# A change to a kernel

A Trainium2 kernel in raw Bass. Each change is traced through the code before it is run; then its result is given, and at the end why.

## The inputs

From the reference program:

~~~python
D_MODEL = 1024
BATCH = 1
SEQ = 256
DEPTH = 1
LRU_WIDTH = D_MODEL // 4
LRU_BLOCKS = 4
LRU_BLOCK_W = LRU_WIDTH // LRU_BLOCKS
LRU_CONV = 4
LRU_C = 8.0
GLA_HEADS = 4
GLA_DV = (D_MODEL // 4) // GLA_HEADS
GLA_DK = GLA_DV // 2
GLA_GATE_RANK = 16
GLA_TAU = 16.0
GLA_CHUNK = 64
MOBA_HEADS = 8
MOBA_DH = (D_MODEL // 2) // MOBA_HEADS
MOBA_BLOCK = 256
MOBA_TOPK = 3
MOBA_Q_CHUNK = 128
REL_BUCKETS = 32
REL_MAX_DIST = 128
D_FF = -(-8 * D_MODEL // (3 * 256)) * 256
GLA_QK_W = GLA_HEADS * GLA_DK
GLA_V_W = GLA_HEADS * GLA_DV
MOBA_W = MOBA_HEADS * MOBA_DH
D_MIX = LRU_WIDTH + GLA_V_W + MOBA_W
IN_SPLITS = (LRU_WIDTH, LRU_WIDTH, GLA_QK_W, GLA_QK_W, GLA_V_W, GLA_GATE_RANK, GLA_V_W, MOBA_W, MOBA_W, MOBA_W)
D_IN = sum(IN_SPLITS)
RMS_EPS = 1e-6
NEG_INF = -1e30
DEPTH_2 = 2
CHUNK = 64
N_A = DEPTH_2 // 2
N_B = DEPTH_2 - N_A
CONV_WIDTH = 3
N_HEADS = 16
HEAD_DIM = D_MODEL // N_HEADS
D_FF_2 = -(-8 * D_MODEL // (3 * 256)) * 256
Q_BLOCK = 128
N_MOD = 6
def setup_inputs(seed=0):
    out = dict(first_inputs(seed))
    for name, value in second_inputs(seed + 1).items():
        if name != "x":
            out[name + "_2"] = value
    return out
def setup_inputs(seed=0):
    import zlib
    import numpy as np
    out = dict(_drawn_inputs(seed))
    spreads = {}
    factors = {'post_mix_norm': 3.05,
     'pre_ffn_norm': 3.246,
     'post_ffn_norm': 4.436,
     'lru_ba': 64.0,
     'lru_bx': 44.181,
     'gla_gate_b': 8.0,
     'gla_norm': 3.808,
     'w_ada_kv_2': 3.003,
     'b_ada_kv_2': 8.0,
     'w_k_2': 4.225,
     'w_f_2': 8.0,
     'b_f_2': 6.888,
     'attn_w_q_2': 4.186}
    for name, (base, spread) in spreads.items():
        noise = np.random.default_rng([zlib.crc32(name.encode()), seed]).standard_normal(out[name].shape)
        drawn = base * np.exp(spread * noise) if base else spread * noise
        out[name] = __import__('jax').numpy.asarray(drawn.astype(out[name].dtype))
    for name, factor in factors.items():
        out[name] = (out[name] * factor).astype(out[name].dtype)
    return out
~~~

## The kernel

This version passes the check below. Parts that the changes do not touch are left out, as marked.

~~~python
import itertools
import math
import numpy as np
import concourse.bass as bass
from concourse import mybir
from concourse.alu_op_type import AluOpType as ALU
F32 = mybir.dt.float32
F32R = mybir.dt.float32r
BF16 = mybir.dt.bfloat16
ACT = mybir.ActivationFunctionType
AX = mybir.AxisListType
P = 128
S = 256
NT = S // P
D = 1024
KB = D // P
DFF = 2816
COLS = 256
TURNS = DFF // COLS
SLOT = KB * COLS
NRAW, NHL, NADA = 4, 4, 2
RMS_EPS, LN_EPS = 1e-6, 1e-5
DEEPNORM_ALPHA = 4.0 ** 0.25
# ... lines 24 to 27 left out
CHUNK = 64
# ... lines 29 to 33 left out
MIX, FFN0, CONV, FFN1, FOXKV, FOXQ, FFN2 = range(7)
# ... lines 35 to 42 left out
def half_uses():
# ... lines 44 to 47 left out
    last, half_of, free_by, side = {}, {}, {}, 0
    for use in uses:
# ... lines 50 to 57 left out
    for stage, ffn in ((CONV, 1), (FOXKV, 2)):
# ... lines 59 to 63 left out
        self.nc, self.made = nc, {}
# ... lines 65 to 85 left out
def weight_slots(t):
# ... lines 87 to 90 left out
    for name, at, more in mixer:
# ... lines 92 to 95 left out
    def ffn(n, w_gate, w_up, w_down, places):
        order = [("gate", 0), ("up", 0), ("gate", 1), ("up", 1), ("down", 0)]
        for turn in range(2, TURNS - 2):
# ... lines 99 to 101 left out
        for kind, turn in order:
            source = t_source(w_down, turn * COLS) if kind == "down" else f_source(w_gate if kind == "gate" else w_up, turn * COLS)
# ... lines 104 to 118 left out
    for name, source in fox:
# ... lines 120 to 122 left out
CHUNKS, PARTS = 14, 4
# ... lines 124 to 127 left out
    places, before, last = [], [], {}
# ... lines 129 to 133 left out
        last[place] = q
# ... lines 135 to 141 left out
class Core:
    def __init__(self, nc, t):
        self.nc, self.t, self.sig = nc, t, Signals(nc)
# ... lines 145 to 148 left out
        self.hi = sb("hi", [P, NHL, SLOT], F32R)
        self.lo = sb("lo", [P, NHL, SLOT], F32R)
        self.x_res = sb("x_res", [P, NT, D])
        self.xs_a = sb("xs_a", [P, KB, 2, S], F32R)
# ... lines 153 to 159 left out
        self.ps = nc.alloc_psum_tensor("ps", [P, 8, 512], F32)
# ... lines 161 to 165 left out
        self.norm_cols = sb("norm_cols", [P, NT, 6])
# ... lines 167 to 172 left out
        self.stats = small[:, 4:16]
        self.pairs = self.half[:, :, :, :].rearrange("p a b n -> p (a b n)").rearrange("p (a b n) -> p a b n", a=4, b=2)
        self.c_row = view(work, 0, D)
        self.scr = [view(work, 4 * D + n * D, D) for n in range(2)]
        self.row_gain = [view(work, 8 * D + n * D, D) for n in range(3)]
        self.x_of = (self.xs_a, self.xs_a, self.xs_b)
# ... lines 179 to 202 left out
        self.at = {name: n for n, (name, _, _) in enumerate(self.slots)}
        self.landings, self.before = [], []
        seen, last = [0] * NRAW, [None] * NRAW
# ... lines 206 to 218 left out
    def chunk(self, n):
        at = slice(n * KB, (n + 1) * KB)
# ... lines 221 to 223 left out
    def tokens_out(self, base):
        return [self.ps[:, base + 2 * tb:base + 2 * tb + 2, :].rearrange("p a n -> p (a n)") for tb in range(NT)]
    def modulation(self, stage, k):
        if stage == MIX:
            return self.col("pre_mix_norm", k), None
        if stage == FFN0:
            return self.col("pre_ffn_norm", k), None
        if stage == CONV:
            return self.acol(1, k), self.acol(0, k)
# ... lines 233 to 241 stand in the diff
TURN_BANK = {MIX: 4, FFN0: 0, CONV: 0, FFN1: 0, FOXKV: 0, FOXQ: 0, FFN2: 0}
# ... lines 243 to 248 stand in the diff
    sp, sig, t = c.nc.sync, c.sig, c.t
    def load(n):
        name, source, place = c.slots[n]
        if c.before[n] is not None:
            sp.wait_ge(sig("w_lo"), c.before[n] + 1)
        dst = c.raw[:, place, :].rearrange("p (k n) -> p k n", k=source.shape[1])
        if source.shape[1] * source.shape[2] < SLOT:
            dst = c.raw[:, place, :].rearrange("p (k n) -> p k n", k=KB)[:, :, 0:source.shape[2]]
        sp.dma_start(dst, source).then_inc(sig(f"w_landed{place}"), 16)
    x_view = t["x"].rearrange("a (t p) n -> p (a t) n", p=P)
    for tb in range(NT):
        sp.dma_start(c.x_res[:, tb, :], x_view[:, tb, :]).then_inc(sig(f"x_landed{tb}"), 16)
    load(0)
    sp.dma_start(c.b_f, t["b_f_2"].rearrange("(h a) -> h a", a=1)).then_inc(sig("gate_landed"), 16)
    for n in range(1, c.at["up0.0"]):
# ... lines 264 to 266 left out
    for n in range(c.at["up0.0"], c.at["up2.0"]):
# ... lines 268 to 270 left out
    for n in range(c.at["up2.0"], len(c.slots)):
        load(n)
    out = t["out"].rearrange("a (t p) n -> p (a t) n", p=P)
    for tb in range(NT):
        for side in range(2):
            part = slice(side * 512, side * 512 + 512)
            sp.wait_ge(sig("out_ok"), 2 * tb + side + 1)
            sp.dma_start(out[:, tb, part], c.x_res[:, tb, part]).then_inc(sig("out_stored"), 16)
    sp.wait_ge(sig("out_stored"), 32 * NT)
def tensor_program(c):
    pe, sig, ps, at = c.nc.tensor, c.sig, c.ps, c.at
    hi, lo, xs_a, xs_b = c.hi, c.lo, c.xs_a, c.xs_b
    def f_slot(name, bank, xs, blocks=2):
# ... lines 284 to 286 left out
        for b in range(blocks):
            out = ps[:, bank + b, :]
            for k in range(KB):
                w = slice(k * COLS + b * P, k * COLS + b * P + P)
                if k:
                    pe.matmul(out[:, 0:S], lo[:, h, w], xs[:, k, 0, :], start=False, stop=False)
                last = pe.matmul(out, hi[:, h, w], xs[:, k, :, :].rearrange("p a n -> p (a n)"), start=(k == 0), stop=(k == KB - 1))
                if not k:
                    pe.matmul(out[:, 0:S], lo[:, h, w], xs[:, k, 0, :], start=False, stop=False)
        last.then_inc(sig("w_used"), 1)
    def f_half(name, bank, xs, tb, blocks=2, stage=None):
        s = at[name]
        h, tok = s % NHL, slice(tb * P, tb * P + P)
        pe.wait_ge(sig("w_lo"), s + 1)
        for b in range(blocks):
            out = ps[:, bank + b, :].rearrange("p (a n) -> p a n", a=2)
            for k in range(KB):
                w = slice(k * COLS + b * P, k * COLS + b * P + P)
                if stage is not None and b == 0 and k % 2 == 0:
                    pe.wait_ge(sig("take_lo"), 4 * (2 * stage + tb) + k // 2 + 1)
                pe.matmul(out[:, :, tok], hi[:, h, w], xs[:, k, :, tok], start=(tb == 0 and k == 0), stop=False, skip_group_check=True)
                if tb == NT - 1:
                    last = pe.matmul(out[:, 0, :], lo[:, h, w], xs[:, k, 0, :], start=False, stop=(k == KB - 1), skip_group_check=True)
        if tb == NT - 1:
            last.then_inc(sig("w_used"), 1)
    def t_half(name, base, xs, k0, tb, first, final):
# ... lines 313 to 328 stand in the diff
    def v_slot(name, bank, xs):
        s = at[name]
        h = s % NHL
        pe.wait_ge(sig("w_lo"), s + 1)
        for tb in range(NT):
            out, tok = ps[:, bank, tb * S:tb * S + S], slice(tb * P, tb * P + P)
            for k in range(KB):
                w = slice(k * COLS, k * COLS + COLS)
# ... lines 337 to 345 stand in the diff
            tr.then_inc(sig("turned"), 1)
    def head(tile, j):
        return tile[64 * (j % 2):64 * (j % 2) + 64, j // 2, :]
    def scores_of(j, q, k, first):
        for block, n in QUERY_BLOCKS:
            tb = block // P
            last = pe.matmul(ps[:, 4 + j, block:block + n], q[:, tb * P:tb * P + P], k[:, 0:n], start=first, stop=True, skip_group_check=True)
# ... lines 353 to 359 left out
    def weigh(probs_t, values, j0, group):
        pe.wait_ge(sig("probs_t"), group + 1)
        for j in range(4):
            out = ps[64 * (j % 2):64 * (j % 2) + 64, 4, (j // 2) * S:(j // 2) * S + S]
            v = slice(64 * (j0 + j), 64 * (j0 + j) + 64)
            pe.matmul(out, values[:, 0, v], probs_t[:, j, 0:S], start=True, stop=False, skip_group_check=True)
            last = pe.matmul(out[:, P:S], values[:, 1, v], probs_t[:, j, S:S + P], start=False, stop=True, skip_group_check=True)
        last.then_inc(sig("weighed"), 1)
# ... lines 368 to 375 stand in the diff
        f_half(names[2], banks[2], xs, 1)
    def gate(n, turn_):
        pe.wait_ge(sig("gate_sum"), n * TURNS + turn_)
        f_slot(f"gate{n}.{turn_}", gate_bank(turn_), c.x_of[n])
    def up(n, turn_):
        pe.wait_ge(sig("up_sum"), n * TURNS + turn_)
        f_slot(f"up{n}.{turn_}", 6, c.x_of[n])
# ... lines 383 to 385 left out
    def down(n, turn_):
        for tb in range(NT):
            down_half(n, turn_, tb)
    def feed_forward(n):
# ... lines 390 to 396 left out
        for turn_ in (TURNS - 2, TURNS - 1):
            gate(n, turn_)
# ... lines 399 to 406 stand in the diff
    pe.wait_ge(sig("f_sum"), SUM["g_lr"])
    f_slot("mq0", 0, xs_a)
# ... lines 409 to 438 left out
        last = pe.matmul(ps[:, n // 2, (n % 2) * S:(n % 2) * S + S], c.wab[:, n, :], c.xc[:, n % 2, :], start=True, stop=True)
# ... lines 440 to 455 left out
    for tb in range(NT):
        last = pe.transpose(ps[:, 6, tb * P:(tb + 1) * P], c.klast[:, tb * P:(tb + 1) * P], c.ident[:, :])
    last.then_inc(sig("klast_turned"), 1)
    pe.wait_ge(sig("klast_t"), 1)
    for n, (bank, to) in enumerate(((6, 0), (7, 0), (6, S))):
        rows = slice(64 * (n % 2), 64 * (n % 2) + 64)
        last = pe.matmul(ps[:, bank, to:to + S], c.klast_t[rows, n // 2, :], c.gv[rows, n // 2, :], start=True, stop=True)
# ... lines 463 to 467 left out
    first = True
    for hp in range(2):
        for n in range(1, 4):
            pe.matmul(ps[:, 4, hp * S + n * CHUNK:hp * S + (n + 1) * CHUNK], c.state[:, n - 1, hp * P:(hp + 1) * P],
                      c.qd[:, n * CHUNK:(n + 1) * CHUNK], start=first, stop=False, skip_group_check=True)
            first = False
    for h in range(4):
        for pr in range(2):
            last = pe.matmul(ps[64 * (h % 2):64 * (h % 2) + 64, 4, (h // 2) * S + pr * P:(h // 2) * S + (pr + 1) * P],
                             c.gv[:, pr, 64 * h:64 * h + 64], c.attn[:, 2 * h + pr, :], start=False, stop=True, skip_group_check=True)
# ... lines 478 to 482 left out
    t_half("w_out0", 0, xs_b, 0, 0, False, False)
    pe.wait_ge(sig("split_lo"), SPLIT["gla"])
# ... lines 485 to 504 stand in the diff
        if held:
            pe.wait_ge(sig("f_sum"), SUM[names[held[-1]]])
# ... lines 507 to 512 left out
    pe.wait_ge(sig("split_lo"), SPLIT["conv2"])
    t_half("conv_out2", 0, xs_b, 4, 0, False, False)
    pe.wait_ge(sig("split_lo"), SPLIT["conv3"])
# ... lines 516 to 542 stand in the diff
    pe.wait_ge(sig("take_lo"), 4 * (2 * FOXQ + 0) + 4)
    f_slot("zf", 0, xs_a, 1)
    pe.wait_ge(sig("take_lo"), 4 * (2 * FOXQ + 1) + 4)
    f_slot("k0", FOX_BANK["k0"], xs_a)
    pe.wait_ge(sig("f_sum"), SUM["zf"])
    f_slot("q0", FOX_BANK["q0"], xs_b)
    pe.wait_ge(sig("f_sum"), SUM["k0"])
    f_slot("q1", FOX_BANK["q1"], xs_b)
    def fox_scores(g):
        for n, j in enumerate(HEAD_ORDER):
# ... lines 553 to 556 left out
            bank = ps[:, 4 + j, :]
            pe.matmul(bank[:, 0:P + S], c.pick[:, 4 * g + j:4 * g + j + 1].to_broadcast([P, P]), c.minus_f[:, :],
                      start=True, stop=False, skip_group_check=True)
            pe.matmul(bank.rearrange("p (a n) -> p a n", a=2)[:, :, 0:P], c.ident16[:, :], c.mask16[:, None, :].to_broadcast([P, 2, P]),
                      start=False, stop=False, skip_group_check=True)
# ... lines 562 to 608 left out
    t_half("fo2", 0, xs_a, 4, 0, False, False)
    pe.wait_ge(sig("split_lo"), SPLIT["fox3"])
    t_half("fo3", 0, xs_a, 6, 0, False, True)
# ... lines 612 to 621 stand in the diff
    down_half(2, TURNS - 1, 0)
    for turn_ in range(TURNS - 3, TURNS):
        down_half(2, turn_, 1)
def scalar_program(c):
    act, sig, t, ps, at, half = c.nc.scalar, c.sig, c.t, c.ps, c.at, c.half
    xs = {"a": c.xs_a, "b": c.xs_b}
    steps = [0]
    def step(instruction):
        steps[0] += 1
        instruction.then_inc(sig("act_step"), 1)
        act.wait_ge(sig("act_step"), steps[0])
    def high(n):
        name, _, place = c.slots[n]
        act.wait_ge(sig(f"w_landed{place}"), c.landings[n])
        if n >= NHL:
            act.wait_ge(sig("w_used"), n - NHL + 1)
        act.activation(c.hi[:, n % NHL, :], c.raw[:, place, :], ACT.Copy).then_inc(sig("w_hi"), 1)
    def half_free(use):
        for name, value in HALF_FREE[use]:
            act.wait_ge(sig(name), value)
# ... lines 642 to 648 stand in the diff
                if shift is None:
                    made = act.activation(c.pairs[:, p, k, :], src, ACT.Copy, scale=scale)
                else:
                    made = act.activation(c.pairs[:, p, k, :], src, ACT.Identity, scale=scale, bias=shift)
            return made
# ... lines 654 to 669 stand in the diff
        act.activation(half[:, HALF_OF[name], :, :], ps[:, bank:bank + 2, S:2 * S], ACT.Copy, scale=scale).then_inc(sig("f_low"), 1)
    def f_low16(name, bank):
        half_free(("f_sum", name))
        act.wait_ge(sig("w_used"), at[name] + 1)
        act.activation(half[0:16, HALF_OF[name], 0, :], ps[0:16, bank, S:2 * S], ACT.Copy).then_inc(sig("f_low"), 1)
    def v_copy(name, bank, dst):
        act.wait_ge(sig("w_used"), at[name] + 1)
        act.activation(dst, ps[:, bank, :].rearrange("p (a n) -> p a n", a=NT), ACT.Copy).then_inc(sig("v_copied"), 1)
    def exps(probs, tile, group):
        neg, total = tile[:, 0:8], tile[:, 8:16]
        act.wait_ge(sig("neg_max"), group + 1)
        for j in range(4):
            for tb, (block, n) in enumerate(QUERY_BLOCKS):
                e = act.activation(probs[:, j, block:block + n], probs[:, j, block:block + n], ACT.Exp,
                                   bias=neg[:, tb * 4 + j:tb * 4 + j + 1], accum_out=total[:, tb * 4 + j:tb * 4 + j + 1])
# ... lines 685 to 692 left out
    def split_high(dst, k, source):
        act.activation(dst[:, k:k + 2, 0, :], source, ACT.Copy).then_inc(sig("split_hi"), 1)
    def weighed_high(dst, k, group):
        act.wait_ge(sig("weighed"), group + 1)
# ... lines 697 to 715 stand in the diff
        def gate_low(turn_):
            act.wait_ge(sig("w_used"), at[f"gate{n}.{turn_}"] + 1)
            if turn_:
                act.wait_ge(sig("gate_sum"), n * TURNS + turn_)
            bank = gate_bank(turn_)
            act.activation(half[:, 0, :, :], ps[:, bank:bank + 2, S:2 * S], ACT.Copy).then_inc(sig("gate_low"), 1)
# ... lines 722 to 724 left out
        def up_low(turn_):
            act.wait_ge(sig("w_used"), at[f"up{n}.{turn_}"] + 1)
# ... lines 727 to 794 left out
    step(act.activation(c.ee, c.ee, ACT.Exp, scale=-1.0))
# ... lines 796 to 811 left out
        last = act.activation(c.ri[:, n, :], ps[:, n // 2, (n % 2) * S:(n % 2) * S + S], ACT.Sigmoid,
                              bias=c.col("lru_ba" if n < 2 else "lru_bx", n % 2))
# ... lines 814 to 816 left out
    act.activation(c.sv[0], c.sv[0], ACT.Exp, scale=-1.0).then_inc(sig("lam_exp"), 1)
# ... lines 818 to 825 left out
    act.activation(c.e_neg, c.cum, ACT.Exp, scale=-1.0).then_inc(sig("gla_exp"), 1)
    last_cum = c.cum.rearrange("p (c n) -> p c n", n=CHUNK)[:, :, CHUNK - 1]
    for n in range(NCH):
        part = slice(n * CHUNK, (n + 1) * CHUNK)
        last = act.activation(c.e_last[:, part], c.cum[:, part], ACT.Exp, scale=-1.0, bias=c.cum[:, (n + 1) * CHUNK - 1:(n + 1) * CHUNK])
# ... lines 831 to 835 left out
    act.activation(c.klast_t, ps[:, 6, 0:S].rearrange("p (a n) -> p a n", a=NT), ACT.Copy).then_inc(sig("klast_t"), 1)
# ... lines 837 to 839 left out
        last = act.activation(c.tt[:, b, :], c.ri[:, b, :], ACT.Tanh, scale=c.sv[3][:, b:b + 1])
# ... lines 841 to 846 left out
    act.activation(c.osq, out_gla, ACT.Square).then_inc(sig("gla_sq"), 1)
# ... lines 848 to 850 left out
    act.activation(c.gelu, c.gelu, ACT.Sigmoid, scale=2.0 * math.sqrt(2.0 / math.pi)).then_inc(sig("gelu_sig"), 1)
# ... lines 852 to 859 left out
    high(at["gate0.0"])
    act.wait_ge(sig("split_lo"), SPLIT["gla"])
    rms_squares(0, 1, "w_out256")
    normed_squares(0, 1)
    high(at["up0.0"])
# ... lines 865 to 871 stand in the diff
    high(at["v0"])
    act.wait_ge(sig("mods"), 2)
    take(CONV, 0)
    rms_squares(1, 2, "down0.10")
    high(at["b0"])
    take(CONV, 1)
    high(at["c1"])
    n = at["c0"]
    for j in range(4):
        for m, kind in enumerate("cvb"):
# ... lines 882 to 887 left out
    high(at["gate1.0"])
    ln_squares(0, 0)
    high(at["up1.0"])
    act.wait_ge(sig("folded"), 1)
    take(FFN1, 0)
    high(at["gate1.1"])
# ... lines 894 to 908 left out
    act.wait_ge(sig("w_used"), at["down1.10"] + 1)
# ... lines 910 to 914 left out
    act.wait_ge(sig("w_used"), at["fv3"] + 1)
    act.activation(c.vN[:, 1, :], c.tokens_out(4)[1], ACT.Copy).then_inc(sig("fox_v_act"), 1)
    def fox_exps(g):
        neg, total = c.soft[:, 0:8], c.soft[:, 8:16]
# ... lines 919 to 936 left out
    step(act.activation(c.ef, c.ef, ACT.Exp, scale=-1.0))
# ... lines 938 to 942 left out
        last = act.activation(c.minus_f[0:16, block:block + n], c.ff[:, 0:n], ACT.Copy, scale=-1.0)
# ... lines 944 to 982 left out
def vector_program(c):
    dve, sig, ps, at, half = c.nc.vector, c.sig, c.ps, c.at, c.half
    xs = {"a": c.xs_a, "b": c.xs_b}
    steps = [0]
    muls = [0]
    def mark(instruction):
        steps[0] += 1
        instruction.then_inc(sig("dve_step"), 1)
    def settle():
        dve.wait_ge(sig("dve_step"), steps[0])
    def step(instruction):
        mark(instruction)
        settle()
    def low(n):
        h, place = n % NHL, c.slots[n][2]
        dve.wait_ge(sig("w_hi"), n + 1)
        dve.tensor_tensor(c.lo[:, h, :], c.raw[:, place, :], c.hi[:, h, :].bitcast(F32), ALU.subtract).then_inc(sig("w_lo"), 1)
    def half_free(use):
        for name, value in HALF_FREE[use]:
            dve.wait_ge(sig(name), value)
    def take(stage, tb):
        dst, tok = xs[TAKE_TO[stage]], slice(tb * P, tb * P + P)
        def scaled(p):
            for k in range(2):
                scale, shift = c.modulation(stage, 2 * p + k)
                src = c.turned_pair(stage, tb, p, k)
                if shift is None:
                    made = dve.tensor_scalar(c.pairs[:, p, k, :], src, scale, None, ALU.mult)
                else:
                    made = dve.tensor_scalar(c.pairs[:, p, k, :], src, scale, shift, ALU.mult, ALU.add)
            made.then_inc(sig("take_tmp"), 1)
        def low_part(p):
            dve.wait_ge(sig("take_hi"), 4 * (2 * stage + tb) + p + 1)
            dve.tensor_tensor(dst[:, 2 * p:2 * p + 2, 1, tok], c.pairs[:, p, :, :], dst[:, 2 * p:2 * p + 2, 0, tok].bitcast(F32),
# ... lines 1017 to 1024 stand in the diff
        dve.wait_ge(sig("f_low"), SUM[name])
        dve.tensor_tensor(dst, ps[:, bank:bank + 2, 0:S], half[:, HALF_OF[name], :, :], ALU.add).then_inc(sig("f_sum"), 1)
    def f_sum16(name, bank, dst):
        dve.wait_ge(sig("f_low"), SUM[name])
        dve.tensor_tensor(dst, ps[0:16, bank, 0:S], half[0:16, HALF_OF[name], 0, :], ALU.add).then_inc(sig("f_sum"), 1)
    def ada_step(q):
        chunk, part = divmod(q, PARTS)
        place = ADA_PLACE[q]
        total, bias = c.chunk(chunk)
        dve.wait_ge(sig(f"ada_landed{place}"), 16 * ADA_PLACE[:q + 1].count(place))
        for b in range(2):
            w = c.ada_raw[:, place, b * D:(b + 1) * D]
            dve.scalar_tensor_tensor(w, w, 1.0, c.c_row, ALU.mult, ALU.mult,
                                     accum_out=total[:, 2 * part + b:2 * part + b + 1]).then_inc(sig("ada_mul"), 1)
        if part == PARTS - 1:
            dve.wait_ge(sig("ada_mul"), 2 * (q + 1))
            dve.scalar_tensor_tensor(total, total, 1.0 if chunk in SCALES else 0.0, bias, ALU.add, ALU.add).then_inc(sig("mods"), 1)
    def fold(slot, ln, layer, scale_chunk):
        g, b = (c.columns(ln + x, layer * KB, KB) for x in ("_g_2", "_b_2"))
        sc = c.ada_cols[:, scale_chunk * KB:(scale_chunk + 1) * KB]
        sh = c.ada_cols[:, (scale_chunk - 1) * KB:scale_chunk * KB]
        dve.tensor_tensor(c.folded[:, slot, 0, :], g, sc, ALU.mult)
        step(dve.tensor_tensor(c.folded[:, slot, 1, :], b, sc, ALU.mult))
# ... lines 1048 to 1076 stand in the diff
            dve.wait_ge(sig("row0_landed"), 16 * (2 + stage))
            dve.wait_ge(sig("row2_landed"), 16 * (2 + stage))
        if add:
            dve.wait_ge(sig("residual"), 4 * stage + part)
            made = dve.tensor_tensor(c.x_res[:, tb, :], c.scr[tb], c.row_gain[2], ALU.add)
        else:
            made = dve.tensor_tensor(c.scr[tb], c.scr[tb], c.row_gain[0], ALU.mult)
        made.then_inc(sig("residual"), 1)
    def logits(probs, tile, group, write, order=HEAD_ORDER):
        for j in order:
            dve.wait_ge(sig("scores"), 4 * group + PLACE[j] + 1)
            for tb, (block, n) in enumerate(QUERY_BLOCKS):
# ... lines 1089 to 1091 left out
        for tb, (block, n) in enumerate(QUERY_BLOCKS):
# ... lines 1093 to 1095 left out
    def divide(probs, tile, group):
        total = tile[:, 8:16]
        dve.wait_ge(sig("exps"), group + 1)
        step(dve.reciprocal(total, total))
# ... lines 1100 to 1104 left out
    def split_low(dst, k, source, name):
        dve.wait_ge(sig("split_hi"), SPLIT[name])
        dve.tensor_tensor(dst[:, k:k + 2, 1, :], source, dst[:, k:k + 2, 0, :].bitcast(F32), ALU.subtract).then_inc(sig("split_lo"), 1)
# ... lines 1108 to 1120 left out
    def feed_forward(n):
        stage = FFN_STAGE[n]
# ... lines 1123 to 1127 left out
        def gate_sum(turn_):
# ... lines 1129 to 1131 left out
            bank = gate_bank(turn_)
            dve.tensor_tensor(c.gg[:, 0, :, :], ps[:, bank:bank + 2, 0:S], half[:, 0, :, :], ALU.add).then_inc(sig("gate_sum"), 1)
        def up_sum(turn_):
# ... lines 1135 to 1137 left out
            dve.tensor_tensor(c.gg[:, 1, :, :], ps[:, 6:8, 0:S], half[:, 1, :, :], ALU.add).then_inc(sig("up_sum"), 1)
# ... lines 1139 to 1191 left out
    for tb in range(NT):
        dve.wait_ge(sig(f"x_landed{tb}"), 16)
        dve.scalar_tensor_tensor(c.scr[tb], c.x_res[:, tb, :], 1.0, c.x_res[:, tb, :], ALU.mult, ALU.mult,
# ... lines 1195 to 1201 stand in the diff
    take(MIX, 1)
    low(1)
    low(2)
# ... lines 1205 to 1210 left out
    dve.tensor_scalar(c.zz, ps[:, 5, 0:S], c.col("gla_gate_b"), None, ALU.add).then_inc(sig("gate_z_ok"), 1)
# ... lines 1212 to 1216 left out
    def moba_logits(g):
        def write(j, tb, out, scores):
            bias = c.moba_bias[:, 4 * g + j, :] if tb else c.moba_bias[:, 4 * g + j, P:S]
            return dve.scalar_tensor_tensor(out, scores, DH ** -0.5, bias, ALU.mult, ALU.add)
# ... lines 1221 to 1237 left out
    for n in range(NCH):
        part = slice(n * CHUNK, (n + 1) * CHUNK)
        made = dve.tensor_tensor_scan(c.cum[:, part], c.ones, c.zz[:, part], 0.0, ALU.mult, ALU.add)
# ... lines 1241 to 1262 left out
        made = dve.tensor_scalar(c.kd[:, h, :], c.zz, c.head_cols[:, h:h + 1], None, ALU.mult)
# ... lines 1264 to 1268 left out
        made = dve.tensor_tensor(c.attn[:, 4 * n:4 * n + 4, :], ps[:, 4 + n, :].rearrange("p (a n) -> p a n", a=4),
                                 c.gla_mask[:, None, :].to_broadcast([P, 4, P]), ALU.mult)
# ... lines 1271 to 1278 left out
    for h in range(4):
        part = c.state[:, :, 64 * h:64 * h + 64]
        made = dve.tensor_scalar(part, part, c.head_cols[:, h:h + 1], None, ALU.mult)
# ... lines 1282 to 1295 left out
        made = dve.tensor_tensor_scan(c.hh[:, b, :], c.aa[:, b, :], c.uu[:, b, :], 0.0, ALU.mult, ALU.add)
    mark(made)
    dve.wait_ge(sig("gla_sums"), 1)
    dve.tensor_scalar(c.osq, ps[:, 5, :].rearrange("p (a n) -> p a n", a=2), 1.0 / 64, RMS_EPS, ALU.mult, ALU.add).then_inc(sig("gla_ms"), 1)
# ... lines 1300 to 1308 left out
        made = dve.scalar_tensor_tensor(c.oo[:, b, :], c.oo[:, b, :], c.col("gla_norm", b), c.gsig[:, b, :], ALU.mult, ALU.mult)
# ... lines 1310 to 1365 left out
    low(at["up1.0"])
    dve.wait_ge(sig("folded"), 1)
    take(FFN1, 0)
    ln_sum(0, 1, 3, "conv_out3")
    low(at["gate1.1"])
    ln_scale(0, 1, 10)
    take(FFN1, 1)
# ... lines 1373 to 1376 left out
    ln_sum(1, 0, 4, "down1.10")
# ... lines 1378 to 1380 left out
    take(FOXKV, 0)
    ln_sum(1, 1, 4, "down1.10")
    low(at["fv2"])
    ln_scale(1, 1, 12)
    low(at["fv3"])
    take(FOXKV, 1)
    dve.wait_ge(sig("w_used"), at["down1.10"] + 1)
    take(FOXQ, 0)
# ... lines 1389 to 1395 stand in the diff
    f_sum16("zf", 0, c.zf)
    dve.wait_ge(sig("f_sum"), SUM["zf"])
    dve.tensor_scalar(c.zf, c.zf, c.b_f, None, ALU.add).then_inc(sig("fox_z"), 1)
    residual(1, 1)
    low(at["q1"])
    f_sum("k0", FOX_BANK["k0"], c.kT[:, 0:2, :])
# ... lines 1402 to 1406 left out
    dve.tensor_tensor_scan(c.ff, c.one, c.zf, 0.0, ALU.mult, ALU.add).then_inc(sig("fox_cum"), 1)
# ... lines 1408 to 1411 left out
        made = dve.scalar_tensor_tensor(c.minus_f[32:48, block:block + n], c.ff[:, 0:n], -1.0, c.minus_f[0:16, block:block + n].bitcast(F32),
                                        ALU.mult, ALU.subtract)
    made.then_inc(sig("minus_f_ok"), 1)
    def q_sum(g):
        bank = FOX_BANK[f"q{g}"]
        dve.wait_ge(sig("f_low"), SUM[f"q{g}"])
        dve.scalar_tensor_tensor(c.qT[g], ps[:, bank:bank + 2, 0:S], DH ** -0.5, half[:, HALF_OF[f"q{g}"], :, :], ALU.mult, ALU.add).then_inc(sig("f_sum"), 1)
# ... lines 1419 to 1426 left out
    def fox_divide(g):
        total = c.soft[:, 8:16]
# ... lines 1429 to 1475 left out
    ln_sum(2, 0, 6, "fo3")
    low(at["gate2.0"])
    ln_scale(2, 0, 13)
    low(at["up2.0"])
    dve.wait_ge(sig("folded"), 4)
    take(FFN2, 0)
    ln_sum(2, 1, 6, "fo3")
    low(at["gate2.1"])
    ln_scale(2, 1, 14)
    take(FFN2, 1)
    feed_forward(2)
# ... lines 1487 to 1493 stand in the diff
        mark(dve.scalar_tensor_tensor(c.x_res[:, tb, :], c.scr[tb], shift, c.row_gain[0], ALU.add, ALU.mult))
        dve.wait_ge(sig("rstd"), 15 + tb)
        settle()
        for side in range(2):
            part = slice(side * 512, side * 512 + 512)
            dve.scalar_tensor_tensor(c.x_res[:, tb, part], c.x_res[:, tb, part], r, c.row_gain[2][:, part],
                                     ALU.mult, ALU.add).then_inc(sig("out_ok"), 1)
def gpsimd_program(c):
    nc, pool, sig, t = c.nc, c.nc.gpsimd, c.sig, c.t
    steps = [0]
    def step(instruction):
        steps[0] += 1
        instruction.then_inc(sig("pool_step"), 1)
        pool.wait_ge(sig("pool_step"), steps[0])
    def ada_load(q):
        place = ADA_PLACE[q]
        if ADA_BEFORE[q] is not None:
            pool.wait_ge(sig("ada_mul"), 2 * (ADA_BEFORE[q] + 1))
        pool.dma_start(c.ada_raw[:, place, :].rearrange("p (k n) -> p k n", k=2), t["ada"][q].rearrange("p (k n) -> p k n", k=2)).then_inc(sig(f"ada_landed{place}"), 16)
    def row_load(n, source):
# ... lines 1514 to 1527 stand in the diff
        for tb in range(NT):
            ln_rstd(tb, 6 + 2 * stage + tb + 1)
    def gate_row(n, chunk):
# ... lines 1531 to 1534 left out
        if n:
            pool.wait_ge(sig("ln_mean"), 2 * n)
        row_load(1, t["gate_rows"][n])
    def feed_forward(n):
        stage = FFN_STAGE[n]
# ... lines 1540 to 1542 left out
    flat = bass.AP(tensor=t["c_2"].tensor, offset=t["c_2"].offset, ap=[[0, P], [1, D]])
# ... lines 1544 to 1546 left out
    for tb in range(NT):
        pool.wait_ge(sig("x_squares"), tb + 1)
        step(pool.tensor_scalar(c.stats[:, 4 + tb:5 + tb], c.stats[:, 4 + tb:5 + tb], 1.0 / D, None, ALU.mult))
        rstd(c.stats[:, 6 + tb:7 + tb], c.stats[:, 4 + tb:5 + tb], RMS_EPS)
    pool.wait_ge(sig("turned"), 4)
# ... lines 1552 to 1569 left out
    step(pool.tensor_tensor(sv[3], sv[3], sv[4], ALU.add))
    pool.tensor_scalar(sv[3], sv[3], 4.0, None, ALU.mult).then_inc(sig("lru_decay"), 1)
    pool.wait_ge(sig("lru_tanh"), 1)
    pool.tensor_scalar(c.aa, c.tt, -1.0, 1.0, ALU.mult, ALU.add).then_inc(sig("lru_1mt"), 1)
# ... lines 1574 to 1577 left out
    step(pool.tensor_scalar(c.gelu, c.gelu, 0.044715, 1.0, ALU.mult, ALU.add))
# ... lines 1579 to 1589 left out
    rms_rstd(1, 4, 4)
    row_load(0, t["post_ffn_norm"][0])
    feed_forward(0)
# ... lines 1593 to 1599 stand in the diff
    for n in range(2):
        ada_load(q + n)
    for n in range(2, 5):
# ... lines 1603 to 1612 left out
    pool.affine_select(out=c.causal, in_=c.causal, compare_op=ALU.is_ge, fill=NEG, base=0, pattern=[[-1, P]],
# ... lines 1614 to 1645 left out
def laid_out(inputs):
# ... lines 1647 to 1654 left out
    for g in range(4):
        part = slice(64 * (g % 2), 64 * (g % 2) + 64)
# ... lines 1657 to 1686 left out
~~~

## The check

Each version is built for the chip and then run in the instruction-level simulator with its race detector on. The run must end, and the outputs must be finite and agree with the reference within bounds. A version can fail by a data race, a semaphore race, a deadlock, NaN or inf, wrong values, a read of memory that it has not written, or a refusal by the build. The simulator fills memory that was never written with NaN and refuses most reads of bytes that still belong to an earlier tile.

## Change 1, to the kernel above

~~~diff
--- before.py
+++ after.py
@@ -233,9 +233,9 @@
         n = 1 if stage == FOXQ else 0
         return self.folded[:, n, 0, k:k + 1], self.folded[:, n, 1, k:k + 1]
     def norm_pieces(self, tb):
-        return [self.norm_cols[:, tb, n:n + 1] for n in range(5)]
+        return [self.norm_cols[:, tb, n:n + 1] for n in range(6)]
     def turned_pair(self, stage, tb, p, k):
-        bank, at = TURN_BANK[stage] + 2 * tb + p % 2, (p // 2) * S + k * P
+        bank, at = TURN_BANK[stage] + 2 * tb + p // 2, (p % 2) * S + k * P
         return self.ps[:, bank, at:at + P]
 TAKE_TO = {MIX: "a", FFN0: "a", CONV: "a", FFN1: "a", FOXKV: "a", FOXQ: "b", FFN2: "b"}
 TURN_OF = {MIX: 0, FFN0: 1, CONV: 2, FFN1: 3, FOXKV: 4, FOXQ: 4, FFN2: 5}
@@ -243,6 +243,11 @@
 FFN_STAGE = (FFN0, FFN1, FFN2)
 CONV_BANK = dict(zip(("c0", "v0", "b0", "c1", "v1", "b1", "c2", "v2", "b2", "c3", "v3", "b3"), (4, 6, 0, 2, 4, 6, 0, 2, 4, 0, 6, 4)))
 FOX_BANK = {"k0": 2, "q0": 0, "q1": 2, "k1": 0, "k2": 2, "k3": 0, "q2": 2, "q3": 0}
+SIDES = (slice(0, 512), slice(512, 1024))
+def side_done(c, tb, side, seam, name):
+    if tb == NT - 1 and side == 1:
+        return c.sig("w_used"), c.at[name] + 1
+    return c.sig("side_done"), 3 * (seam - 1) + 2 * tb + side + 1
 def gate_bank(turn):
     return 0 if turn == 1 else 4
 def sync_program(c):
@@ -313,16 +318,21 @@
         s = at[name]
         h, tok = s % NHL, slice(tb * P, tb * P + P)
         pe.wait_ge(sig("w_lo"), s + 1)
-        for k in range(2):
-            for xpart, wpart, side in ((0, hi, 0), (0, hi, 1), (0, lo, 0), (0, lo, 1), (1, hi, 0), (1, hi, 1)):
-                w = wpart[:, h, k * D + side * 512:k * D + side * 512 + 512]
-                last = pe.matmul(ps[:, base + 2 * tb + side, :], xs[:, k0 + k, xpart, tok], w,
-                                 start=first and k == 0 and xpart == 0 and wpart is hi,
-                                 stop=final and k == 1 and xpart == 1, skip_group_check=True)
+        parts = [(k, xpart, wpart, side) for k in range(2) for xpart, wpart, side in
+                 ((0, hi, 0), (0, hi, 1), (0, lo, 0), (0, lo, 1), (1, hi, 0), (1, hi, 1))]
+        if final:
+            parts.sort(key=lambda part: part[3])
+        for n, (k, xpart, wpart, side) in enumerate(parts):
+            w = wpart[:, h, k * D + side * 512:k * D + side * 512 + 512]
+            last = pe.matmul(ps[:, base + 2 * tb + side, :], xs[:, k0 + k, xpart, tok], w,
+                             start=first and k == 0 and xpart == 0 and wpart is hi,
+                             stop=final and k == 1 and xpart == 1, skip_group_check=True)
+            if final and n == 5:
+                last.then_inc(sig("side_done"), 1)
         if tb == NT - 1:
             last.then_inc(sig("w_used"), 1)
         elif final:
-            last.then_inc(sig("block0_done"), 1)
+            last.then_inc(sig("side_done"), 1)
     def t_slot(name, base, xs, k0, first):
         for tb in range(NT):
             t_half(name, base, xs, k0, tb, first, False)
@@ -337,9 +347,10 @@
                 for n, (xpart, weights) in enumerate(((0, hi[:, h, w]), (0, lo[:, h, w]), (1, hi[:, h, w]))):
                     last = pe.matmul(out, xs[:, k, xpart, tok], weights, start=(k == 0 and n == 0), stop=(k == KB - 1 and n == 2))
         last.then_inc(sig("w_used"), 1)
-    def turn(stage, source, tb):
-        for first in range(2):
-            for p in (first, first + 2):
+    def turn(stage, source, tb, ready, value):
+        for side in range(2):
+            pe.wait_ge(sig(ready), value + side)
+            for p in (2 * side, 2 * side + 1):
                 for k in range(2):
                     feature = (2 * p + k) * P
                     tr = pe.transpose(c.turned_pair(stage, tb, p, k), source[:, feature:feature + P], c.ident[:, :])
@@ -368,8 +379,7 @@
     def first_slots(names, banks, xs, stage, ready, value, source):
         f_half(names[0], banks[0], xs, 0, 2, stage)
         f_half(names[1], banks[1], xs, 0)
-        pe.wait_ge(sig(ready), value)
-        turn(stage, source, 1)
+        turn(stage, source, 1, ready, value)
         f_half(names[2], banks[2], xs, 0)
         f_half(names[0], banks[0], xs, 1, 2, stage)
         f_half(names[1], banks[1], xs, 1)
@@ -399,8 +409,7 @@
             up(n, turn_)
     pe.wait_ge(sig("masks_landed"), 16)
     for tb in range(NT):
-        pe.wait_ge(sig("normed"), tb + 1)
-        turn(MIX, c.scr[tb], tb)
+        turn(MIX, c.scr[tb], tb, "normed", 2 * tb + 1)
     f_half("g_lr", 0, xs_a, 0, 1, MIX)
     f_half("g_lr", 0, xs_a, 1, 1, MIX)
     f_slot("gqk", 2, xs_a)
@@ -485,20 +494,18 @@
     t_half("w_out256", 0, xs_b, 2, 0, False, True)
     t_half("w_out768", 0, xs_b, 6, 1, False, False)
     t_half("w_out0", 0, xs_b, 0, 1, False, False)
-    pe.wait_ge(sig("normed"), 3)
-    turn(FFN0, c.scr[0], 0)
+    turn(FFN0, c.scr[0], 0, "normed", 5)
     t_half("w_out256", 0, xs_b, 2, 1, False, True)
-    first_slots(("gate0.0", "up0.0", "gate0.1"), (4, 6, 0), c.x_of[0], FFN0, "normed", 4, c.scr[1])
+    first_slots(("gate0.0", "up0.0", "gate0.1"), (4, 6, 0), c.x_of[0], FFN0, "normed", 7, c.scr[1])
     feed_forward(0)
     down_half(0, TURNS - 3, 0)
     down_half(0, TURNS - 2, 0)
     down_half(0, TURNS - 1, 0)
     down_half(0, TURNS - 3, 1)
     down_half(0, TURNS - 2, 1)
-    pe.wait_ge(sig("x_added"), 3)
-    turn(CONV, c.x_res[:, 0, :], 0)
+    turn(CONV, c.x_res[:, 0, :], 0, "x_added", 5)
     down_half(0, TURNS - 1, 1)
-    first_slots(("c0", "v0", "b0"), (4, 6, 0), xs_a, CONV, "x_added", 4, c.x_res[:, 1, :])
+    first_slots(("c0", "v0", "b0"), (4, 6, 0), xs_a, CONV, "x_added", 7, c.x_res[:, 1, :])
     names = list(CONV_BANK)
     for n in range(3, 12):
         held = [m for m in range(n) if CONV_BANK[names[m]] == CONV_BANK[names[n]]]
@@ -516,27 +523,24 @@
     t_half("conv_out3", 0, xs_b, 6, 0, False, True)
     t_half("conv_out1", 0, xs_b, 2, 1, False, False)
     t_half("conv_out2", 0, xs_b, 4, 1, False, False)
-    pe.wait_ge(sig("normed"), 5)
-    turn(FFN1, c.scr[0], 0)
+    turn(FFN1, c.scr[0], 0, "normed", 9)
     t_half("conv_out3", 0, xs_b, 6, 1, False, True)
     pe.wait_ge(sig("f_sum"), SUM["b3"])
-    first_slots(("gate1.0", "up1.0", "gate1.1"), (4, 6, 0), c.x_of[1], FFN1, "normed", 6, c.scr[1])
+    first_slots(("gate1.0", "up1.0", "gate1.1"), (4, 6, 0), c.x_of[1], FFN1, "normed", 11, c.scr[1])
     feed_forward(1)
     down_half(1, TURNS - 3, 0)
     down_half(1, TURNS - 2, 0)
     down_half(1, TURNS - 1, 0)
     down_half(1, TURNS - 3, 1)
     down_half(1, TURNS - 2, 1)
-    pe.wait_ge(sig("normed"), 7)
-    turn(FOXKV, c.scr[0], 0)
+    turn(FOXKV, c.scr[0], 0, "normed", 13)
     down_half(1, TURNS - 1, 1)
     def fox_values(n, tb):
         pe.wait_ge(sig("take_lo"), 4 * (2 * FOXKV + tb) + n + 1)
         t_half(f"fv{n}", 4, xs_a, 2 * n, tb, n == 0, n == 3)
     for n in range(3):
         fox_values(n, 0)
-    pe.wait_ge(sig("normed"), 8)
-    turn(FOXKV, c.scr[1], 1)
+    turn(FOXKV, c.scr[1], 1, "normed", 15)
     fox_values(3, 0)
     for n in range(4):
         fox_values(n, 1)
@@ -612,10 +616,9 @@
     t_half("fo0", 0, xs_a, 0, 1, True, False)
     t_half("fo1", 0, xs_a, 2, 1, False, False)
     t_half("fo2", 0, xs_a, 4, 1, False, False)
-    pe.wait_ge(sig("normed"), 9)
-    turn(FFN2, c.scr[0], 0)
+    turn(FFN2, c.scr[0], 0, "normed", 17)
     t_half("fo3", 0, xs_a, 6, 1, False, True)
-    first_slots(("gate2.0", "up2.0", "gate2.1"), (4, 6, 0), c.x_of[2], FFN2, "normed", 10, c.scr[1])
+    first_slots(("gate2.0", "up2.0", "gate2.1"), (4, 6, 0), c.x_of[2], FFN2, "normed", 19, c.scr[1])
     feed_forward(2)
     down_half(2, TURNS - 3, 0)
     down_half(2, TURNS - 2, 0)
@@ -642,7 +645,6 @@
     def take(stage, tb):
         dst, tok = xs[TAKE_TO[stage]], slice(tb * P, tb * P + P)
         def scaled(p):
-            act.wait_ge(sig("turned"), 4 * TURN_OF[stage] + 2 * tb + 2)
             for k in range(2):
                 scale, shift = c.modulation(stage, 2 * p + k)
                 src = c.turned_pair(stage, tb, p, k)
@@ -654,16 +656,13 @@
         def high_part(p):
             act.activation(dst[:, 2 * p:2 * p + 2, 0, tok], c.pairs[:, p, :, :], ACT.Copy).then_inc(sig("take_hi"), 1)
         half_free(("take", stage, tb))
-        made = scaled(1)
-        act.wait_ge(sig("take_tmp"), 2 * (2 * stage + tb) + 1)
-        high_part(0)
-        step(made)
-        high_part(1)
-        made = scaled(3)
-        act.wait_ge(sig("take_tmp"), 2 * (2 * stage + tb) + 2)
-        high_part(2)
-        step(made)
-        high_part(3)
+        for p in range(2):
+            act.wait_ge(sig("take_tmp"), 2 * (2 * stage + tb) + p + 1)
+            high_part(p)
+        act.wait_ge(sig("turned"), 4 * TURN_OF[stage] + 2 * tb + 2)
+        for p in (2, 3):
+            step(scaled(p))
+            high_part(p)
     def f_low(name, bank, scale=1.0):
         half_free(("f_sum", name))
         act.wait_ge(sig("w_used"), at[name] + 1)
@@ -697,19 +696,20 @@
         split_high(dst, k, ps[:, 4, :].rearrange("p (a n) -> p a n", a=2))
     def mean_square(dst, source, total, **more):
         act.activation(dst, source, ACT.Square, scale=1.0 / 32, accum_out=total, **more).then_inc(sig("squares"), 1)
-    def block_done(tb, held, name):
-        if tb == 0:
-            act.wait_ge(sig("block0_done"), held)
-        else:
-            act.wait_ge(sig("w_used"), at[name] + 1)
-    def rms_squares(tb, held, name):
-        block_done(tb, held, name)
-        mean_square(c.scr[tb], c.tokens_out(0)[tb], c.stats[:, tb:tb + 1])
+    def rms_squares(tb, seam, name):
+        for side, part in enumerate(SIDES):
+            act.wait_ge(*side_done(c, tb, side, seam, name))
+            made = act.activation(c.scr[tb][:, part], c.tokens_out(0)[tb][:, part], ACT.Square, scale=1.0 / 32,
+                                  accum_out=c.stats[:, 8 * side + tb:8 * side + tb + 1])
+        made.then_inc(sig("squares"), 1)
     def normed_squares(tb, added):
-        act.wait_ge(sig("x_added"), added)
-        mean_square(c.scr[tb], c.x_res[:, tb, :], c.stats[:, 4 + tb:5 + tb])
+        for side, part in enumerate(SIDES):
+            act.wait_ge(sig("x_added"), added + side)
+            made = act.activation(c.scr[tb][:, part], c.x_res[:, tb, part], ACT.Square, scale=1.0 / 32,
+                                  accum_out=c.stats[:, 4 + 6 * side + tb:5 + 6 * side + tb])
+        made.then_inc(sig("squares"), 1)
     def ln_squares(stage, tb):
-        total, minus_mean, sq, r, shift = c.norm_pieces(tb)
+        total, minus_mean, sq, r, shift, more = c.norm_pieces(tb)
         act.wait_ge(sig("ln_mean"), 2 * stage + tb + 1)
         mean_square(c.tokens_out(0)[tb], c.scr[tb], sq, bias=minus_mean)
     def feed_forward(n):
@@ -865,7 +865,7 @@
     take(FFN0, 0)
     rms_squares(1, 1, "w_out256")
     high(at["gate0.1"])
-    normed_squares(1, 2)
+    normed_squares(1, 3)
     take(FFN0, 1)
     feed_forward(0)
     rms_squares(0, 2, "down0.10")
@@ -1017,8 +1017,8 @@
                               ALU.subtract).then_inc(sig("take_lo"), 1)
         half_free(("take", stage, tb))
         dve.wait_ge(sig("turned"), 4 * TURN_OF[stage] + 2 * tb + 1)
-        scaled(0)
-        scaled(2)
+        for p in range(2):
+            scaled(p)
         for p in range(4):
             low_part(p)
     def f_sum(name, bank, dst):
@@ -1048,29 +1048,35 @@
         dve.tensor_tensor(c.folded[:, slot, 1, :], c.folded[:, slot, 1, :], sh, ALU.add).then_inc(sig("folded"), 1)
     def add_rms(tb, rstd, gain):
         dve.wait_ge(sig("rstd"), rstd)
-        step(dve.scalar_tensor_tensor(c.scr[tb], c.tokens_out(0)[tb], c.stats[:, 2 + tb:3 + tb], gain, ALU.mult, ALU.mult))
-        dve.tensor_tensor(c.x_res[:, tb, :], c.x_res[:, tb, :], c.scr[tb], ALU.add).then_inc(sig("x_added"), 1)
+        for part in SIDES:
+            mark(dve.scalar_tensor_tensor(c.scr[tb][:, part], c.tokens_out(0)[tb][:, part], c.stats[:, 2 + tb:3 + tb], gain[:, part], ALU.mult, ALU.mult))
+        for side, part in enumerate(SIDES):
+            dve.wait_ge(sig("dve_step"), steps[0] - 1 + side)
+            dve.tensor_tensor(c.x_res[:, tb, part], c.x_res[:, tb, part], c.scr[tb][:, part], ALU.add).then_inc(sig("x_added"), 1)
     def pre_norm(tb, rstd):
         dve.wait_ge(sig("rstd"), rstd)
-        dve.tensor_scalar(c.scr[tb], c.x_res[:, tb, :], c.stats[:, 6 + tb:7 + tb], None, ALU.mult).then_inc(sig("normed"), 1)
-    def ln_sum(stage, tb, held, name):
-        total, minus_mean, sq, r, shift = c.norm_pieces(tb)
+        for part in SIDES:
+            dve.tensor_scalar(c.scr[tb][:, part], c.x_res[:, tb, part], c.stats[:, 6 + tb:7 + tb], None, ALU.mult).then_inc(sig("normed"), 1)
+    def ln_sum(stage, tb, seam, name):
+        total, minus_mean, sq, r, shift, more = c.norm_pieces(tb)
         if stage:
             dve.wait_ge(sig("residual"), 4 * stage)
         if tb == 0:
             dve.wait_ge(sig("row1_landed"), 16 * (stage + 1))
-            dve.wait_ge(sig("block0_done"), held)
-        else:
-            dve.wait_ge(sig("w_used"), at[name] + 1)
-        step(dve.tensor_tensor(c.scr[tb], c.tokens_out(0)[tb], c.row_gain[1], ALU.mult))
-        step(dve.scalar_tensor_tensor(c.scr[tb], c.x_res[:, tb, :], DEEPNORM_ALPHA, c.scr[tb], ALU.mult, ALU.add, accum_out=total))
-        dve.tensor_scalar(minus_mean, total, -1.0 / (32 * D), None, ALU.mult).then_inc(sig("ln_mean"), 1)
+        for side, part in enumerate(SIDES):
+            dve.wait_ge(*side_done(c, tb, side, seam, name))
+            step(dve.tensor_tensor(c.scr[tb][:, part], c.tokens_out(0)[tb][:, part], c.row_gain[1][:, part], ALU.mult))
+            mark(dve.scalar_tensor_tensor(c.scr[tb][:, part], c.x_res[:, tb, part], DEEPNORM_ALPHA, c.scr[tb][:, part], ALU.mult, ALU.add,
+                                          accum_out=(total, more)[side]))
+        settle()
+        dve.tensor_scalar(minus_mean, total, more, -1.0 / (32 * D), ALU.add, ALU.mult).then_inc(sig("ln_mean"), 1)
     def ln_scale(stage, tb, rstd):
-        total, minus_mean, sq, r, shift = c.norm_pieces(tb)
+        total, minus_mean, sq, r, shift, more = c.norm_pieces(tb)
         dve.wait_ge(sig("rstd"), rstd)
         dve.wait_ge(sig("ln_mean"), 2 * stage + tb + 1)
         step(dve.scalar_tensor_tensor(shift, minus_mean, 32.0, r, ALU.mult, ALU.mult))
-        dve.tensor_scalar(c.scr[tb], c.scr[tb], r, shift, ALU.mult, ALU.add).then_inc(sig("normed"), 1)
+        for part in SIDES:
+            dve.tensor_scalar(c.scr[tb][:, part], c.scr[tb][:, part], r, shift, ALU.mult, ALU.add).then_inc(sig("normed"), 1)
     def residual(stage, part):
         tb, add = divmod(part, 2)
         if part == 0:
@@ -1195,7 +1201,8 @@
                                  accum_out=c.stats[:, 4 + tb:5 + tb]).then_inc(sig("x_squares"), 1)
     for tb in range(NT):
         dve.wait_ge(sig("rstd"), tb + 1)
-        dve.tensor_scalar(c.scr[tb], c.x_res[:, tb, :], c.stats[:, 6 + tb:7 + tb], None, ALU.mult).then_inc(sig("normed"), 1)
+        for part in SIDES:
+            dve.tensor_scalar(c.scr[tb][:, part], c.x_res[:, tb, part], c.stats[:, 6 + tb:7 + tb], None, ALU.mult).then_inc(sig("normed"), 1)
     low(0)
     dve.wait_ge(sig("cols_landed"), 16)
     take(MIX, 0)
@@ -1389,7 +1396,7 @@
     low(at["zf"])
     take(FOXQ, 1)
     low(at["k0"])
-    dve.wait_ge(sig("block0_done"), 5)
+    dve.wait_ge(*side_done(c, 0, 1, 5, "fv3"))
     dve.tensor_copy(c.vN[:, 0, :], c.tokens_out(4)[0]).then_inc(sig("fox_v"), 1)
     low(at["q0"])
     residual(1, 0)
@@ -1487,7 +1494,7 @@
     dve.wait_ge(sig("row0_landed"), 16 * 5)
     dve.wait_ge(sig("row2_landed"), 16 * 5)
     for tb in range(NT):
-        total, minus_mean, sq, r, shift = c.norm_pieces(tb)
+        total, minus_mean, sq, r, shift, more = c.norm_pieces(tb)
         ln_sum(3, tb, 7, "down2.10")
         dve.wait_ge(sig("ln_mean"), 6 + tb + 1)
         step(dve.tensor_scalar(shift, minus_mean, 32.0, None, ALU.mult))
@@ -1514,14 +1521,18 @@
         flat = bass.AP(tensor=source.tensor, offset=source.offset, ap=[[0, P], [1, D]])
         with nc.allow_non_contiguous_dma(reason="one row on all partitions"):
             pool.dma_start(c.row_gain[n], flat).then_inc(sig(f"row{n}_landed"), 16)
-    def rstd(dst, mean_square, eps):
-        step(pool.tensor_scalar(dst, mean_square, eps, None, ALU.add))
+    def rstd(dst, mean_square, eps, more=None):
+        if more is None:
+            step(pool.tensor_scalar(dst, mean_square, eps, None, ALU.add))
+        else:
+            step(pool.tensor_scalar(dst, mean_square, more, eps, ALU.add, ALU.add))
         pool.tensor_tensor(dst, dst, c.pow_half[:, 0:1], ALU.pow).then_inc(sig("rstd"), 1)
     def rms_rstd(tb, squares, at_):
         pool.wait_ge(sig("squares"), squares)
-        rstd(c.stats[:, at_ + 2 + tb:at_ + 3 + tb], c.stats[:, at_ + tb:at_ + tb + 1], RMS_EPS)
+        more = (10 if at_ else 8) + tb
+        rstd(c.stats[:, at_ + 2 + tb:at_ + 3 + tb], c.stats[:, at_ + tb:at_ + tb + 1], RMS_EPS, c.stats[:, more:more + 1])
     def ln_rstd(tb, squares):
-        total, minus_mean, sq, r, shift = c.norm_pieces(tb)
+        total, minus_mean, sq, r, shift, more = c.norm_pieces(tb)
         pool.wait_ge(sig("squares"), squares)
         rstd(r, sq, LN_EPS)
     def ln_rstds(stage):
@@ -1593,7 +1604,7 @@
     gate_row(0, 2)
     rms_rstd(0, 5, 0)
     rms_rstd(1, 6, 0)
-    pool.wait_ge(sig("x_added"), 4)
+    pool.wait_ge(sig("x_added"), 8)
     row_load(0, t["ln1_g_2"][0])
     row_load(2, t["ln1_b_2"][0])
     q = ADA_AT[CONV]
~~~

### Trace

**Step 1. Hunks in order.**
- `norm_pieces` yields 6 columns of `norm_cols`.
- `turned_pair` picks its bank by `p // 2`.
- `SIDES` and `side_done` are added.
- `t_half` sorts its final matmuls by side and increments `side_done`.
- `turn` waits once per side; `first_slots` and all `turn` callers get new counts of `normed` and `x_added`.
- ACT `take` drains DVE's pairs 0,1, then makes 2,3. DVE `take` scales 0,1.
- `rms_squares` and `normed_squares` work in two halves, with the side-1 sums in `stats` 8 to 11.
- `add_rms`, `pre_norm`, `ln_sum`, `ln_scale` and the first norm loop work in halves.
- The DVE copy of `vN` waits on `side_done`.
- Pool `rstd` takes `more`, and Pool waits for `x_added` 8.

**Step 2. `side_done` counts.** With `final`, the stable sort puts six side-0 matmuls at n = 0..5 and six side-1 matmuls at n = 6..11. For tb 0, n = 5 increments and the last matmul increments again; for tb 1, n = 5 increments `side_done` and the last increments `w_used`. That is 3 per seam. The helper gives 3*(seam-1)+2*tb+side+1. Seam 1 has 1, 2, 3; seam 4 has 10, 11, 12; seam 7 has 19, 20, 21. The `vN` copy asks `side_done(c, 0, 1, 5, "fv3")` = 14, which is tb 0's last matmul of `fv3`. The printed seams are w_out256, down0.10, conv_out3, down1.10, fv3, fo3 and down2.10, passed as 1, 2, 3, 4, 5, 6, 7. `down_half`'s body is left out, so its `final` is taken on the evidence of the old `block0_done` counts. No instruction carries both increments.

**Step 3. Accumulation after the sort.** Could reordering disturb a `start`? All printed final calls have `first` False, so no bit is cleared, and each bank gets its six terms with the final ones at k = 1, xpart 1. The sums keep their order within a bank.

**Step 4. Bank sharing at a seam.** `rms_squares` reads `tokens_out(0)[tb][:, 0:512]`, bank 2*tb, while PE still writes bank 2*tb+1. The Trainium skill's PSUM page makes a collision a matter of the same bank and quadrant, and these are different banks. `ln_sum` on DVE does the same. `ln_squares` writes both banks, but waits `ln_mean`, which follows the side-1 wait. PE is finished there.

**Step 5. `turn` and its sources.** Side 0 transposes p = 0,1, features 0..511; side 1 has p = 2,3, features 512..1023. These equal `SIDES`. `normed` counts: MIX 1..4 (waits 1,2 and 3,4), FFN0 5..8, FFN1 9..12, FOXKV 13..16, FFN2 17..20. The waits start at 5, 7, 9, 11, 13, 15, 17, 19. `x_added`: MIX's result gives 1..4, FFN0's gives 5..8, and CONV waits start at 5 and 7. `normed_squares(0,1)` waits 1,2; `normed_squares(1,3)` waits 3,4.

**Step 6. Overwriting accumulators in CONV.** `turn(CONV, ..., "x_added", 5)` writes bank 0 while DVE may still have work. `add_rms` issues both products with `mark`, so with steps[0] = N, side 0 waits N-1, meaning the bank-0 read is finished, then adds and increments to 5. The bank-1 read was issued before that add, so it is over too, and PE writes only bank 0. Side 1's add waits N before 6. ACT's squares are behind `rstd`. Each transpose bank is free when it is written.

**Step 7. `take`.** `turned_pair` now sends pairs 0,1 to bank B+2tb and 2,3 to the next. DVE reads the first after `turned` +1, while PE writes the second; ACT reads the second after `turned` +2. No bank is shared. DVE increments `take_tmp` for p = 0,1; ACT waits +1 and +2 and copies pairs 0 and 1. Then `step(scaled(p))` completes pair 2 before `high_part(2)`, likewise 3. `take_hi` still rises 1..4 in order, and `low_part(p)` waits +p+1. DVE's two scaled calls need nothing from ACT, so no cycle arises.

**Step 8. Earlier write to `xs`.** ACT now writes `dst` for pair 0 without its own `turned` wait. Might PE still read the old xs? `take_tmp` follows DVE's wait for the first side's transposes, and PE matmuls complete in program order, so xs reads issued before those transposes are over; for FOXQ, whose transposes come before `down1.10`'s last reads, both engines first wait for `w_used` at `down1.10`. `pairs` aliases `half`: DVE now writes pair 1 and ACT pair 2. Both engines still call `half_free(("take", stage, tb))`, whose table is partly left out. Previous pairs were consumed by `take_lo`, which each take's last reader supplies.

**Step 9. Banks reused after a take.** `gate0.1` goes to banks 0,1 once `f_half(names[0], ..., 0, 2, stage)` waited `take_lo` up to 4, which needs ACT's `take_hi` 4 and so its reads of bank 1. For FOXQ, `zf` in bank 0 waits the same fourth count. FOXQ rereads banks 0..3 with the same DVE/ACT division.

**Step 10. Scratch halves.** `normed_squares` side 0 writes `scr[tb][:, 0:512]` once DVE's first add has completed its read; DVE's side-1 add reads only the other half. `pre_norm` rewrites scr behind `rstd`, which follows both squares. x_res halves are complete through that same chain.

**Step 11. Statistics columns.** `stats` spans 12 columns. rms sums go to tb and 8+tb; normed sums to 4+tb and 10+tb. Pool's `more` is 8+tb for at_ = 0 and 10+tb for at_ = 4. Results go to 2,3 and 6,7. No printed line uses 8..11 otherwise. `squares` increments on the second activation, and ScalarE's queue is strict FIFO, so the first sum is covered. The total is 1 per call as before, so `rms_rstd(0, 5, 0)` and `rms_rstd(1, 6, 0)` hold.

**Step 12. LayerNorm sums.** `norm_cols` has width 6, so index 5 is in bounds. Side 0's accumulate is marked; side 1's `step` settles it, and the last mark gets `settle()` before `tensor_scalar(minus_mean, total, more, ...)`. That gives (total+more)*-1/(32D). One [P,1] pointer with one fp32 immediate is legal by the VectorE page. Pool's `tensor_scalar` with `more` touches SBUF only; a rule against such a pointer on Pool is not stated.

**Step 13. Later waits.** Pool loads row 0 and row 2 after `x_added` 8, the last add of FFN0, so `gain` is no longer read. DVE `residual` overwrites scr after transposes; `low_part(3)` still depends on ACT's `turned` +2. Hidden lines could still hold an old count of `normed`, `x_added` or `block0_done`; none printed does.

**Step 14. Weighing.** No fault was found in counts, banks or operands. The riskiest new access is PE's bank-0 transpose for CONV after DVE's PSUM reads, closed by PE's wait for `x_added` 5, whose add DVE issues after both products. The remaining risk lies in left-out lines. The forecast is that it passes.

Verdict before the run: it passes the check (chance of passing: 88 in 100).

### Result

The version passed the check. It also gave the right result on a Trainium2 chip.

## Why change 1 passed

A near version failed with a data race:

~~~text
PsumBankConflict: PSUM bank conflict (core 0): DVE READ(ps) and the earlier Activation READ(ps) both use PSUM bank 4, partitions 0-31, and nothing orders them: the earlier instruction is Activation instruction #7 and engine DVE is only synchronized with Activation instructions through #5.
Prior Instruction I-366 : ACT Activation out=[dt.float32@half_set+384:[[1024, 128], [1, 128]]] in=[dt.float32@ps_set+2432:[[4096, 128], [1, 128]], 0, dt.float32@cols_set+3:[[235, 128], [1, 1]], 0] func=ActivationFunctionType.Copy  update:S[act_step]++1
[cut]
~~~

From that version to this one:

~~~diff
--- before.py
+++ after.py
@@ -646,5 +646,4 @@
         dst, tok = xs[TAKE_TO[stage]], slice(tb * P, tb * P + P)
         def scaled(p):
-            act.wait_ge(sig("turned"), 4 * TURN_OF[stage] + 2 * tb + p // 2 + 1)
             for k in range(2):
                 scale, shift = c.modulation(stage, 2 * p + k)
@@ -658,14 +657,11 @@
             act.activation(dst[:, 2 * p:2 * p + 2, 0, tok], c.pairs[:, p, :, :], ACT.Copy).then_inc(sig("take_hi"), 1)
         half_free(("take", stage, tb))
-        made = scaled(1)
-        act.wait_ge(sig("take_tmp"), 2 * (2 * stage + tb) + 1)
-        high_part(0)
-        step(made)
-        high_part(1)
-        made = scaled(3)
-        act.wait_ge(sig("take_tmp"), 2 * (2 * stage + tb) + 2)
-        high_part(2)
-        step(made)
-        high_part(3)
+        for p in range(2):
+            act.wait_ge(sig("take_tmp"), 2 * (2 * stage + tb) + p + 1)
+            high_part(p)
+        act.wait_ge(sig("turned"), 4 * TURN_OF[stage] + 2 * tb + 2)
+        for p in (2, 3):
+            step(scaled(p))
+            high_part(p)
     def f_low(name, bank, scale=1.0):
         half_free(("f_sum", name))
@@ -1021,6 +1017,6 @@
                               ALU.subtract).then_inc(sig("take_lo"), 1)
         half_free(("take", stage, tb))
-        for p in (0, 2):
-            dve.wait_ge(sig("turned"), 4 * TURN_OF[stage] + 2 * tb + p // 2 + 1)
+        dve.wait_ge(sig("turned"), 4 * TURN_OF[stage] + 2 * tb + 1)
+        for p in range(2):
             scaled(p)
         for p in range(4):
~~~

The weakest place is the division of pairs inside `take`. With `turned_pair` now using `p // 2`, pairs 0 and 1 share one bank and pairs 2 and 3 the next. The split must follow: DVE runs `for p in range(2): scaled(p)`, and ACT waits `4 * TURN_OF[stage] + 2 * tb + 2` and then scales pairs 2 and 3. Each bank is therefore read by one engine.

The near version kept the old split, with DVE on 0 and 2 and ACT on 1 and 3. The message names an ACT read at `ps_set+2432`, which is 4*512 + 384. That is bank 4, offset 256 + 128: MIX, tb 0, p = 1, k = 1, as `cols_set+3` also shows. The DVE read is not printed; it is likely `scaled(0)`, which reads bank 4 after the same `turned` count. Nothing orders two reads that both follow one transpose group.

The rule is in the message and in the Trainium skill's PSUM page: two engines on one bank and quadrant must be ordered, reads against reads included. Before the change, `p % 2` put pairs 0 and 2 in one bank and 1 and 3 in the other, which matched the old split.

The trace in hindsight. Step 7 decided it: it places pairs 0,1 and 2,3 in different banks, gives each bank to one engine and concludes "No bank is shared". 

Step 14 ranks the CONV transpose in bank 0 as riskiest, while the run points to the division in step 7.

Steps 2, 8 and 13 lean on left-out lines: `down_half`, the `HALF_FREE` table and any hidden old counts. Step 11 infers from FIFO order that the first accumulator has landed. The simulator pass settles the left-out counts as the checker sees them. The right result on the chip agrees with step 11 but does not establish that inference as a rule.

To carry over. When a change moves transposed pieces between PSUM banks, list for each bank which engine reads each piece and behind which wait; two engines reading one bank and quadrant need an order even if neither writes.
